# A change to a kernel

A Trainium2 kernel in Tile. Each change is traced through the code before it is run; then its result is given, and at the end why.

## The inputs

From the reference program:

~~~python
D_MODEL = 1024
BATCH = 1
SEQ = 512
DEPTH = 1
PLE_DIM = 256
EPS = 1e-6
SSD_HEADDIM = 64
SSD_INNER = D_MODEL
SSD_HEADS = SSD_INNER // SSD_HEADDIM
SSD_GROUPS = 2
SSD_STATE = 128
SSD_CONV = 4
SSD_CHUNK = 128
SSD_CONV_CH = SSD_INNER + 2 * SSD_GROUPS * SSD_STATE
CONF_CH = D_MODEL
CONF_KERNEL = 31
OFF_XBC = SSD_INNER
OFF_DT = OFF_XBC + SSD_CONV_CH
OFF_GLU = OFF_DT + SSD_HEADS
OFF_GATE = OFF_GLU + 2 * CONF_CH
N_IN = OFF_GATE + 2 * D_MODEL
N_GROUPS = 4
EXPERTS_PER_GROUP = 8
N_EXPERTS = N_GROUPS * EXPERTS_PER_GROUP
TOP_K = 2
D_EXPERT = 512
MOE_BLOCK = 256
kernel_name = 'hybrid_ssd_conformer_hmoe_block'
~~~

The reference program's inputs, by name, type and shape:

~~~text
x: float32 [1, 512, 1024]
p: float32 [1, 1, 512, 256]
norm_mix_g: float32 [1, 1024]
w_in: float32 [1, 1024, 6672]
ssd_conv_w: float32 [1, 4, 1536]
ssd_conv_b: float32 [1, 1536]
ssd_dt_bias: float32 [1, 16]
ssd_a_log: float32 [1, 16]
ssd_d: float32 [1, 16]
ssd_norm_g: float32 [1, 1024]
w_ssd_out: float32 [1, 1024, 1024]
conf_dw_w: float32 [1, 31, 1024]
conf_dw_b: float32 [1, 1024]
conf_ln_g: float32 [1, 1024]
conf_ln_b: float32 [1, 1024]
w_conf_out: float32 [1, 1024, 1024]
w_o: float32 [1, 1024, 1024]
norm_ffn_g: float32 [1, 1024]
router_group_w: float32 [1, 1024, 4]
router_group_b: float32 [1, 4]
router_expert_w: float32 [1, 1024, 32]
router_expert_b: float32 [1, 32]
expert_w_gate: float32 [1, 32, 1024, 512]
expert_w_up: float32 [1, 32, 1024, 512]
expert_w_down: float32 [1, 32, 512, 1024]
norm_ple_g: float32 [1, 1024]
w_ple_gate: float32 [1, 1024, 1024]
w_ple_proj: float32 [1, 256, 1024]
final_norm_g: float32 [1024]
~~~

## The kernel

This version passes the check below. Parts that the changes do not touch are left out, as marked.

~~~python
from collections import defaultdict
import math
from contextlib import ExitStack
import concourse.bass as bass
import concourse.tile as tile
from concourse import mybir
from concourse._compat import with_exitstack
F32 = mybir.dt.float32
F32R = mybir.dt.float32r
BF = mybir.dt.bfloat16
I32 = mybir.dt.int32
AF = mybir.ActivationFunctionType
OP = mybir.AluOpType
AX = mybir.AxisListType
D = 1024
T = 512
NT = T // 128
KD = D // 128
EPS = 1e-6
INNER = 1024
NH = 16
HD = 64
CONV_CH = 1536
OFF_XBC = INNER
OFF_DT = OFF_XBC + CONV_CH
OFF_GLU = OFF_DT + NH
OFF_GATE = OFF_GLU + 2 * D
NEXP = 32
NGRP = 4
PER = 8
DE = 512
SL = 64
ST = 32
QS = 4 * ST
PLE = 256
CK = 31
_CH = {}
# ... lines 38 to 42 left out
NCHAN = _o
NFIX = 4
PLAN = ["22 22", "22 211", "31 211", "22 211", "31 211", "22 211", "211"]
GROUPS = []
CAP = []
# ... lines 48 to 57 left out
RANK = [0] * NEXP
for _i, _b in enumerate(sorted(range(NEXP), key=lambda b: (b >= NFIX, -CAP[b], b))):
    RANK[_b] = _i
_CST = {}
PAGES = 11
BT = dict(room=8, raw=20, hi=1, page=1.27, mm=3.5, cap=5.0, sp=5, fill=[1.8, 0.9], late=[7, 2])
TUNE = dict(
# ... lines 65 to 76 left out
NCST = _o
class Parts:
    def __init__(self, tiles, n):
        self.tiles = tiles
        self.n = n
    def __getitem__(self, i):
        t = self.tiles[i[1] // self.n]
        return t[i[0], i[2]] if self.n == 1 else t[i[0], i[1] % self.n, i[2]]
class Timed:
    def __init__(self, eng, clock, cost):
        self.eng = eng
        self.clock = clock
        self.cost = cost
    def __getattr__(self, name):
        f = getattr(self.eng, name)
        def call(*a, **k):
            o = k["out"] if "out" in k else a[0] if a else None
            if o is not None and hasattr(o, "shape"):
                n = 1
                for v in o.shape[1:]:
                    n *= v
                self.clock[0] += self.cost(n, name)
            return f(*a, **k)
        return call
class Core:
    def __init__(self, nc):
        self.nc = nc
        self.pe = [0.0]
        self.dve = [0.0]
        self.vector = Timed(nc.vector, self.dve, lambda n, f: n / 960 + (0.13 if f == "scalar_tensor_tensor" else 0.07))
        self.tensor = Timed(nc.tensor, self.pe, lambda n, f: max(0.107, n / 2350))
    def __getattr__(self, name):
        return getattr(self.nc, name)
@with_exitstack
def tile_hybrid(ctx: ExitStack, tc: tile.TileContext, x, p, chan, rowv, rows, cst, w_in, w_ssd, w_conf, w_o,
                rw, eg, eu, ed, w_pg, w_pp, out, dbg=None):
    nc = Core(tc.nc)
    sb = ctx.enter_context(tc.tile_pool(name="sb", bufs=1))
    ps = ctx.enter_context(tc.tile_pool(name="ps", bufs=1, space=bass.MemoryType.PSUM))
    dr = ctx.enter_context(tc.tile_pool(name="dr", bufs=1, space=bass.MemoryType.DRAM))
    ctx.enter_context(tc.manual_schedule())
    def st(shape, dt, tag, bufs=1):
        return sb.tile(shape, dt, name=tag, tag=tag, bufs=bufs)
    def acc():
        return ps.tile([128, 512], F32, name="acc", tag="acc", bufs=6)
    def acc2():
        return ps.tile([128, 512], F32, name="acc2", tag="acc2", bufs=2)
    def mm(o, a, b, start, stop):
        nc.tensor.matmul(o, a, b, start=start, stop=stop)
        if b.dtype == F32:
            nc.pe[0] += max(0.1, 3 * o.shape[-1] / 2370)
    chv = st([128, NCHAN], F32, "chan")
    nc.gpsimd.dma_start(chv, chan)
    def ch(n, i, w=1):
        o = _CH[n][0]
        return chv[:, o + i:o + i + w]
    rwv = st([128, rowv.shape[1]], F32, "rowv")
    nc.gpsimd.dma_start(rwv, rowv.to_broadcast([128, rowv.shape[1]]))
    ident = st([128, 128], F32, "ident")
    nc.gpsimd.memset(ident, 0.0)
    nc.gpsimd.affine_select(out=ident, in_=ident, compare_op=OP.not_equal, fill=1.0, base=0,
                            pattern=[[-1, 128]], channel_multiplier=1)
    tri = st([128, 128], F32, "tri")
    nc.gpsimd.memset(tri, 1.0)
    nc.gpsimd.affine_select(out=tri, in_=tri, compare_op=OP.is_ge, fill=0.0, base=0,
                            pattern=[[1, 128]], channel_multiplier=-1)
    ones = st([128, 128], F32, "ones")
    nc.gpsimd.memset(ones, 1.0)
    identr = st([128, 128], F32R, "identr")
    nc.vector.tensor_copy(identr, ident)
    negm = st([128, 128], F32, "k2", 4)
    nc.gpsimd.memset(negm, 0.0)
    nc.gpsimd.affine_select(out=negm, in_=negm, compare_op=OP.is_ge, fill=-1e30, base=0,
                            pattern=[[1, 128]], channel_multiplier=-1)
    negr = st([128, 128], F32R, "negr")
    nc.vector.tensor_copy(negr, negm)
    def junk():
        return st([128, D], BF, "k2", 4)
    def mean_sq(ss, n, w):
        x = st([128, w], F32, "rsx", 2)
        nc.vector.tensor_scalar(x, ss, 1.0 / n, EPS, op0=OP.mult, op1=OP.add)
        return x
    def rstd_of(x, w):
        i = st([128, w], I32, "rsi")
        nc.vector.tensor_scalar(i, x.bitcast(I32), 1, None, op0=OP.logical_shift_right)
        nc.vector.tensor_scalar(i, i, -1.0, 1597463007.0, op0=OP.mult, op1=OP.add)
        nc.vector.tensor_scalar(x, x, -0.5, None, op0=OP.mult)
        r = st([128, w], F32, "rst", 3)
        y = i.bitcast(F32)
        t = st([128, w], F32, "rsx", 2)
        for _ in range(3):
            if w == 1:
                nc.vector.scalar_tensor_tensor(t, y, x, y, op0=OP.mult, op1=OP.mult)
            else:
                nc.vector.tensor_mul(t, y, y)
                nc.vector.tensor_mul(t, t, x)
            nc.vector.scalar_tensor_tensor(r, t, 1.5, y, op0=OP.add, op1=OP.mult)
            y = r
        return r
    def split_t(dsth, dstl, src, g):
        if g is not None:
            nc.scalar.activation(dsth, src, AF.Copy, scale=g)
            nc.vector.scalar_tensor_tensor(dstl, src, g, dsth, op0=OP.mult, op1=OP.subtract)
        else:
            nc.scalar.copy(dsth, src)
            nc.vector.tensor_sub(dstl, src, dsth)
    pend = {}
    def page(shape, dt, key):
        v = pend.pop(key, None)
        if v is None:
            v = st([128, 4 * T], dt, "w", PAGES)
            pend[key] = v[:, 2 * T:]
            v = v[:, :2 * T]
        return v.rearrange("p (a b) -> p a b", b=shape[2]) if len(shape) == 3 else v
    def pages(n, dt):
        k = object()
        return Parts([page([128, 2, T], dt, k) for _ in range(n)], 2)
    al = slice(None)
    LAG = TUNE["lag"]
    LEAD = TUNE["lead"]
    units = []
    loads = []
    jobs = defaultdict(list)
    state = {"pairs": 0, "n": 0, "load": 0, "room": 4, "split": 0, "lo": 0, "credit": 0, "top": 0}
    def load(src, wide):
        loads.append(dict(src=src, wide=wide))
        return loads[-1]
    def unit(src, mms, cost=0.0, plain=False):
        srcs = [] if src is None else src if isinstance(src, list) else [src]
        units.append(dict(lds=[load(s, plain) for s in srcs], mms=mms, cost=cost, plain=plain))
        return len(units) - 1
    def job(n, f, *a):
        jobs[n].append((f, a))
    tasks = []
    def task(early, late, cost, f, *a):
        tasks.append((early, late, cost, f, a))
    def pump():
        while state["load"] < len(loads):
# ... lines 215 to 218 left out
            if ld["wide"]:
                state["room"] -= 2
                ld["t"] = st([128] + list(src.shape[1:]), F32, "w", PAGES)
            else:
                state["room"] -= 1
                ld["t"] = page([128] + list(src.shape[1:]), F32, "raw")
            nc.sync.dma_start(ld["t"], src)
            state["load"] += 1
    def free(n):
        state["room"] += n
    def split_hi():
        n = state["split"]
        if n >= len(units):
            return False
        u = units[n]
        if u["lds"] and not u["plain"]:
            ld = u["lds"][0]
            if "t" not in ld:
                pump()
            if "t" not in ld:
                assert n >= NB
                return False
            u["raw"] = ld["t"]
            u["wh"], u["wl"] = [page(list(u["raw"].shape), F32R, n) for _ in range(2)]
            nc.scalar.copy(u["wh"], u["raw"])
        state["split"] += 1
        return True
    def split_lo():
        n = state["lo"]
        if n >= state["split"]:
            return
        state["lo"] += 1
        u = units[n]
        if u["lds"] and not u["plain"]:
            nc.vector.tensor_sub(u["wl"], u["raw"], u["wh"])
            free(1)
    def split():
        split_hi()
        split_lo()
    def issue(n):
        while jobs.get(n):
            f, a = jobs[n].pop(0)
            f(*a)
        balance()
    def mid():
        issue(state["n"] - 0.5)
    def fill_pe(n, room):
        while room > 0:
            t = min((t for t in tasks if t[0] <= n), key=lambda t: t[1], default=None)
            if t is None:
                return
            tasks.remove(t)
            state["credit"] -= t[2]
            room -= t[2]
            t[3](*t[4])
    def after(u):
# ... lines 275 to 278 left out
        state["credit"] = min(state["credit"] + BT["page"] * (2 if u["plain"] else 1) * len(u["lds"]) - u["cost"], BT["cap"])
        while True:
            t = min((t for t in tasks if t[0] <= n), key=lambda t: t[1], default=None)
            if t is None or (state["credit"] <= 0 and t[1] > n):
                break
            tasks.remove(t)
            state["credit"] -= t[2]
            t[3](*t[4])
    def step():
# ... lines 288 to 297 left out
        if u["plain"]:
            ws = [ld["t"] for ld in u["lds"]]
            u["mms"](ws)
            free(2 * len(ws))
        elif u["mms"] is not None:
            u["mms"](u["wh"], u["wl"])
        after(u)
    def run(upto=None):
        while state["n"] < (len(units) if upto is None else upto):
            step()
    def block(w, r0, nr, c0, ncol):
        return lambda: w[r0:r0 + nr, c0:c0 + ncol].rearrange("(k p) n -> p k n", p=128)
    P = {}
    def proj(key, w, c0, ah, alo):
        def mms(wh, wl):
            pt = acc()
            P[key] = pt
            for k in range(KD):
                if k == KD // 2:
                    mid()
                mm(pt, wh[:, k, :], ah[al, k, al], k == 0, False)
                mm(pt, wh[:, k, :], alo[al, k, al], False, False)
                mm(pt, wl[:, k, :], ah[al, k, al], False, k == KD - 1)
        return unit(block(w, 0, D, c0, 128), mms)
    def tokproj(key, w, ah, alo, n, done=None, pre=None):
        first = None
        for kb in range(4):
            def mms(wh, wl, kb=kb):
                if kb == 0:
                    P[key, n] = [acc() for _ in range(NT)]
                for c in range(NT):
                    cs = slice(c * 128, (c + 1) * 128)
                    for kk in range(2):
                        k = 2 * kb + kk
                        o = P[key, n][c]
                        mm(o, ah[al, k, cs], wh[:, kk, :], k == 0, False)
                        mm(o, ah[al, k, cs], wl[:, kk, :], False, False)
                        mm(o, alo[al, k, cs], wh[:, kk, :], False, k == KD - 1)
                    if kb == 3 and done is not None:
                        done(c)
            if kb == 3 and pre is not None:
                pre()
            i = unit(block(w, kb * 256, 256, n * 512, 512), mms)
            first = i if first is None else first
        return first
    xl, xn = [Parts([page([128, D], F32, "x") for _ in range(NT)], 1) for _ in range(2)]
    ss = st([128, NT], F32, "ss", 2)
    for c in range(NT):
        nc.sync.dma_start(xl[al, c, al], x[c * 128:(c + 1) * 128, :])
        nc.scalar.activation(junk(), xl[al, c, al], AF.Square, accum_out=ss[:, c:c + 1])
    uh = st([128, KD, T], F32R, "uh")
    ul = st([128, KD, T], F32R, "ul")
    def first_norm():
        pts = [acc() if k < 6 else acc2() for k in range(KD)]
        for c in (0, 1, 3, 2):
            if c in (0, 3):
                b = c // 2 * 2
                r = rstd_of(mean_sq(ss[:, b:b + 2], D, 2), 2)
            if c == 3:
                split_hi()
            if c == 2:
                nc.scalar.activation(xn[al, c, al], xl[al, c, al], AF.Copy, scale=r[:, 0:1])
            else:
                nc.vector.tensor_scalar(xn[al, c, al], xl[al, c, al], r[:, c % 2:c % 2 + 1], None, op0=OP.mult)
            for k in range(KD):
                nc.tensor.transpose(pts[k][:, c * 128:(c + 1) * 128], xn[al, c, slice(k * 128, (k + 1) * 128)], ident)
        split_lo()
        for k in range(KD):
            split_t(uh[:, k, :], ul[:, k, :], pts[k], ch("mix", k))
    cj = [None] * KD
    queues = []
    def fill(n):
        for i in range(n):
            if not queues:
                return
            q = queues[1 if i % 3 == 1 and len(queues) > 1 else 0]
            q.pop(0)()
            if not q:
                queues.remove(q)
    def balance():
        nc.dve[0] = max(nc.dve[0], nc.pe[0] - LAG)
        i = 0
        while queues and nc.dve[0] < nc.pe[0] + LEAD:
            q = queues[1 if i % 3 == 1 and len(queues) > 1 else 0]
            q.pop(0)()
            if not q:
                queues.remove(q)
            i += 1
    ln = {}
    def late():
        if "late" not in ln:
            t = pages(2, F32)
            ln["late"] = [t[al, i, al] for i in range(4)]
        return ln["late"]
    live = [0]
    def room_glu():
        while live[0] >= 3 and queues:
            fill(1)
        live[0] += 1
    def glu(j):
        nb = proj(("b", j), w_in, OFF_GLU + D + 128 * j, uh, ul)
        na = proj(("a", j), w_in, OFF_GLU + 128 * j, uh, ul)
        loc = {}
        def sig():
            g = st([128, CK - 1 + T], F32, "glu", 3)
            nc.gpsimd.memset(g[:, :CK - 1], 0.0)
            nc.scalar.activation(g[:, CK - 1:], P.pop(("b", j)), AF.Tanh, scale=0.5)
            loc["g"] = g
        def mul():
            g = loc["g"]
            nc.vector.scalar_tensor_tensor(g[:, CK - 1:], g[:, CK - 1:], 1.0, P.pop(("a", j)), op0=OP.add, op1=OP.mult)
            def first():
                c = st([128, T], F32, "cj", 9) if j < 6 else late()[j - 6]
                nc.scalar.activation(c, g[:, CK - 1:], AF.Identity, bias=ch("dwb", j),
                                     scale=ch("dww", CK * j + CK - 1))
                cj[j] = c
            def tap(i):
                c = cj[j]
                nc.vector.scalar_tensor_tensor(c, g[:, i:i + T], ch("dww", CK * j + i), c, op0=OP.mult, op1=OP.add)
                if i == CK - 2:
                    live[0] -= 1
                    if "sum" not in ln:
                        ln["sum"] = st([128, T], F32, "cj", 9)
                        nc.vector.tensor_copy(ln["sum"], c)
                    else:
                        nc.vector.tensor_add(ln["sum"], ln["sum"], c)
# ... lines 424 to 434 left out
    def xbc(j):
        n = proj(("x", j), w_in, OFF_XBC + 128 * j, uh, ul)
        loc = {}
        def head():
            a = st([128, T], F32, "k2", 4)
            nc.scalar.activation(a, P["x", j], AF.Identity, bias=ch("c4b", j), scale=ch("c4w", 4 * j + 3))
            loc["a"] = a
        def conv():
            pt = P.pop(("x", j))
            a = loc["a"]
            for i in range(3):
                s = 3 - i
                nc.vector.scalar_tensor_tensor(a[:, s:], pt[:, :T - s], ch("c4w", 4 * j + i), a[:, s:],
                                               op0=OP.mult, op1=OP.add)
                fill(1)
        def silu():
            a = loc["a"]
            loc["d"] = a if j < 8 else bt[:, j - 8, :] if j < 10 else ct[:, j - 10, :]
            nc.scalar.activation(loc["d"], a, AF.Silu)
        def trans():
            if not xs:
                xs.extend(pages(2, F32) for _ in range(2))
            tp = acc()
            for c in range(NT):
                nc.tensor.transpose(tp[:, c * 128:(c + 1) * 128], loc["d"][:, c * 128:(c + 1) * 128], ident)
            loc["t"] = tp
        def out_():
            v = loc["t"].rearrange("p (c n) -> p c n", n=128)
            if j < 8:
                for i, t in enumerate(xs[j // 4].tiles):
                    nc.scalar.copy(t[:, :, (j % 4) * 128:(j % 4 + 1) * 128], v[:, 2 * i:2 * i + 2, :])
            else:
                nc.scalar.copy(btok[:, :, j - 8, :], v)
        job(n + 1, head)
        job(n + 1, conv)
        job(n + 2, silu)
        if j < 10:
            job(n + 3, trans)
            job(n + 3, out_)
        return n
    z = st([128, NT, D], F32, "Z")
    def z_quarter(i):
        pt = [None, None]
        def mms(kb, wh, wl):
            if kb == 0:
                pt[:] = [acc(), acc()]
            for c in range(NT):
                if c == 2:
                    mid()
                cs = slice(c * 128, (c + 1) * 128)
                o = pt[c // 2][:, (c % 2) * 256:(c % 2 + 1) * 256]
                for kk in range(4):
                    k = 4 * kb + kk
                    mm(o, uh[al, k, cs], wh[:, kk, :], k == 0 and c % 2 == 0, False)
                    mm(o, uh[al, k, cs], wl[:, kk, :], False, False)
                    mm(o, ul[al, k, cs], wh[:, kk, :], False, k == KD - 1 and c % 2 == 1)
        def epi(b):
            nc.scalar.activation(z[:, 2 * b:2 * b + 2, i * 256:(i + 1) * 256],
                                 pt[b].rearrange("p (c n) -> p c n", n=256), AF.Silu)
        for kb in range(2):
            n = unit(block(w_in, kb * 512, 512, i * 256, 256), lambda wh, wl, kb=kb: mms(kb, wh, wl))
        for b in range(2):
            job(n + 1, epi, b)
    dtw = st([128, KD, 16], F32, "k2", 4)
    nc.gpsimd.dma_start(dtw, w_in[:, OFF_DT:OFF_DT + 16].rearrange("(k p) n -> p k n", p=128))
    S = {}
    W = [128, NT, 16]
    def sm(n, b=1):
        return st(W, F32, n, b)
    def dtw_split():
        dtp = st([128, KD, 2, 16], F32R, "m", 2)
        nc.scalar.copy(dtp[:, :, 0, :], dtw)
        nc.vector.tensor_sub(dtp[:, :, 1, :], dtw, dtp[:, :, 0, :])
        S["dtp"] = dtp
    def dt0():
        dtp = S.pop("dtp")
        pt = acc()
        for k in range(KD):
            w = dtp[:, k].rearrange("p a n -> p (a n)")
            mm(pt[:32], w, uh[:, k, :], k == 0, False)
            mm(pt[:32], w, ul[:, k, :], False, k == KD - 1)
        dh = st([32, T], F32, "hm")
        nc.scalar.copy(dh, pt[:32])
        sel2 = st([32, 16], F32, "sel2")
        nc.vector.tensor_add(sel2, ident[:32, :16], ident[:32, 16:32])
        S.update(dh=dh, sel2=sel2)
    def dt1():
        p2 = acc()
        for c in range(NT):
            mm(p2[:, c * 16:(c + 1) * 16], S["dh"][:, c * 128:(c + 1) * 128], S["sel2"], True, True)
        raw = sm("et")
        nc.vector.tensor_add(raw, p2[:, :64].rearrange("p (c n) -> p c n", n=16), rwv[:, None, 0:16].to_broadcast(W))
        e = sm("dtx", 4)
        nc.scalar.activation(e, raw, AF.Abs)
        nc.scalar.activation(e, e, AF.Exp, scale=-1.0)
        ea = st([128, 16], F32, "ea")
        nc.scalar.activation(ea, rwv[:, 16:32], AF.Exp)
        S.update(raw=raw, e=e, ea=ea)
    def dt2():
        raw, e = S["raw"], S["e"]
        q = sm("dtx", 4)
        nc.vector.tensor_scalar(q, e, 2.0, None, op0=OP.add)
        nc.vector.reciprocal(q, q)
        s = sm("dtx", 4)
        nc.vector.tensor_mul(s, e, q)
        s2 = sm("dtx", 4)
        nc.vector.tensor_mul(s2, s, s)
        a = sm("nac")
        nc.vector.tensor_scalar(a, s2, 1.0 / 17, 1.0 / 15, op0=OP.mult, op1=OP.add)
        for m in (13, 11, 9, 7, 5, 3, 1):
            nc.vector.tensor_mul(a, a, s2)
            nc.vector.tensor_scalar(a, a, 1.0 / m, None, op0=OP.add)
        nc.vector.tensor_mul(a, a, s)
        nc.vector.tensor_scalar(raw, raw, 0.0, None, op0=OP.max)
        dt = sm("dt")
# ... lines 550 to 559 left out
    def dt3():
        dta = S["dta"]
        fl = dta.rearrange("p c n -> p (c n)")
        pc = acc()
        mm(pc[:, :64], tri, fl, True, True)
        mm(pc[:, 64:128], ones, fl, True, True)
        ph = acc()
        for c in range(NT):
            mm(ph[:16, c * 128:(c + 1) * 128], dta[:, c, :], tri, True, True)
        S.update(pc=pc, ph=ph)
    def dt4():
# ... lines 571 to 592 left out
    def r3(v):
        return v.rearrange("p (h q) -> p h q", q=HD)
    B8 = [128, 8, HD]
    C = [dict() for _ in range(NT)]
    def ssd_cb(c):
        cs = slice(c * 128, (c + 1) * 128)
        pcb = acc()
        for g in range(2):
            mm(pcb[:, g * 128:(g + 1) * 128], bt[:, g, cs], ct[:, g, cs], True, True)
        cb = st([128, 2, 128], F32, "cb", 2)
        nc.scalar.copy(cb, pcb[:, :256].rearrange("p (g n) -> p g n", n=128))
        C[c]["cb"] = cb
    def ssd_decay(c, q):
        cs = slice(c * 128, (c + 1) * 128)
        pg = acc()
        mm(pg, identr, negr[:, None, :].to_broadcast([128, 4, 128]), True, False)
        for i in range(4):
            hh = 4 * q + i
# ... lines 611 to 617 left out
    def ssd_mix(c, q):
        m = C[c]["m", q]
        g = q // 2
        nc.vector.tensor_tensor(m, m, C[c]["cb"][:, g:g + 1, :].to_broadcast([128, 4, 128]), op=OP.mult)
    def ssd_diag(c, q):
        if q % 2 == 0:
            C[c]["py", q // 2] = acc2()
        for i in range(4):
            hh = 4 * q + i
            mm(C[c]["py", q // 2][:, (hh % 8) * 64:(hh % 8 + 1) * 64], C[c]["m", q][:, i, :],
               xs[hh // 8][al, c, slice((hh % 8) * 64, (hh % 8 + 1) * 64)], True, True)
    def ssd_skip(c):
        y = st([128, D], F32, "k4", 2)
        for g in range(2):
            gs = slice(g * 512, (g + 1) * 512)
            nc.vector.tensor_tensor(r3(y[:, gs]), r3(xs[g][al, c, al]),
                                    rwv[:, 32 + 8 * g:40 + 8 * g, None].to_broadcast(B8), op=OP.mult)
        C[c]["y"] = y
    def ssd_sum(c, g):
        gs = slice(g * 512, (g + 1) * 512)
        nc.vector.tensor_add(C[c]["y"][:, gs], C[c]["y"][:, gs], C[c].pop(("py", g)))
    def ssd_off(c, g):
        cs = slice(c * 128, (c + 1) * 128)
        po = acc()
        mm(po, ct[:, g, cs], prev[g], True, True)
        t = st([128, T], F32, "k2", 4)
        for i in range(8):
            nc.scalar.activation(t[:, i * HD:(i + 1) * HD], po[:, i * HD:(i + 1) * HD], AF.Copy,
                                 scale=S["et"][:, c, 8 * g + i:8 * g + i + 1])
        C[c]["off", g] = t
    def ssd_add(c, g):
        gs = slice(g * 512, (g + 1) * 512)
        nc.vector.tensor_add(C[c]["y"][:, gs], C[c]["y"][:, gs], C[c].pop(("off", g)))
    def ssd_state(c, g):
        xw = st([128, T], F32, "k2", 4)
        for i in range(8):
            nc.scalar.activation(xw[:, i * HD:(i + 1) * HD], xs[g][al, c, slice(i * HD, (i + 1) * HD)], AF.Copy,
                                 scale=S["wd"][:, c, 8 * g + i:8 * g + i + 1])
        C[c]["xw", g] = xw
    def ssd_carry(c, g):
        pst = acc()
        mm(pst, btok[:, c, g, :], C[c].pop(("xw", g)), True, True)
        if c == 0:
            prev[g] = st([128, T], F32, f"prev{g}")
            nc.scalar.copy(prev[g], pst)
        else:
            nw = prev[g]
            nc.vector.tensor_tensor(r3(nw), r3(nw), S["cd"][:, c, g * 8:(g + 1) * 8, None].to_broadcast(B8), op=OP.mult)
            nc.vector.tensor_add(nw, nw, pst)
    def ssd_gate(c):
        y = C[c]["y"]
        nc.vector.tensor_mul(y, y, z[:, c, :])
    def ssd_sq(c):
        s1 = st([128, 1], F32, "ss1", 2)
        nc.scalar.activation(junk(), C[c]["y"], AF.Square, accum_out=s1)
        C[c]["r"] = rstd_of(mean_sq(s1, INNER, 1), 1)
    def ssd_scale(c):
        nc.scalar.activation(C[c]["y"], C[c]["y"], AF.Copy, scale=C[c]["r"])
    def ssd_norm(c, k2):
# ... lines 677 to 681 left out
        pt = acc()
        for kk in range(4):
            k = 4 * k2 + kk
            nc.tensor.transpose(pt[:, kk * 128:(kk + 1) * 128], y[:, k * 128:(k + 1) * 128], ident)
        for kk in range(4):
            k = 4 * k2 + kk
            split_t(yhl["h"][al, k, cs], yhl["l"][al, k, cs], pt[:, kk * 128:(kk + 1) * 128], ch("ssdg", k))
    class Late:
        def __init__(self, key):
            self.key = key
        def __getitem__(self, i):
            return yhl[self.key][i]
# ... lines 694 to 711 left out
    def step_jobs(js):
        for o, f, a in sorted(js, key=lambda j: j[0]):
            job(o, f, *a)
    m1 = []
    def gate_sig1(j):
        if j < 2:
            m1.append(st([128, T], F32, "cj", 9))
        elif j == 2:
            t = pages(2, F32)
            m1.extend(t[al, i, al] for i in range(4))
        elif j == 6:
            m1.extend(late()[2:])
        nc.scalar.activation(m1[j], P.pop(("g", j)), AF.Tanh, scale=0.5)
    def gate_mul(j):
        nc.vector.scalar_tensor_tensor(m1[j], m1[j], 1.0, P.pop(("o", j)), op0=OP.add, op1=OP.mult)
    gc = {}
    def gate_sig2(j):
        if not gc:
            gc["t"] = st([128, KD, T], F32, "Z")
        nc.scalar.activation(gc["t"][:, j, :], P.pop(("g2", j)), AF.Tanh, scale=0.5)
    def gate_conv(j):
        n = proj(("g2", j), w_in, OFF_GATE + D + 128 * j, uh, ul)
        job(n + 1, gate_sig2, j)
    def gate_ssd(j):
        n = proj(("g", j), w_in, OFF_GATE + 128 * j, uh, ul)
        job(n + 1 if j < 2 else max(n + 1, XD + 0.5), gate_sig1, j)
    def ssd_out(j):
        n = proj(("o", j), w_ssd, 128 * j, Late("h"), Late("l"))
        job(n + 1, gate_mul, j)
        if j == KD - 1:
            job(n, free, 2)
    KIND = {"g": gate_ssd, "c": gate_conv, "u": glu, "o": ssd_out, "x": xbc, "z": z_quarter}
    seq = TUNE["seq"].split()
    at = {}
    n = 0
    for w in seq:
        at[w] = n
        n += {"z": 2, "u": 2}.get(w[0], 1) if w not in ("ssd", "ln") else 0
    f0, NLN = at["ssd"], at["ln"]
    ZD = max(at["z%d" % i] for i in range(4)) + 1
    def halve():
        nc.vector.tensor_scalar(ch("dww", 0, KD * CK), ch("dww", 0, KD * CK), 0.5, None, op0=OP.mult)
# ... lines 754 to 758 left out
    XD = math.ceil(max(j[0] for j in js if j[1] in (ssd_diag, ssd_skip)))
# ... lines 760 to 766 left out
    def ln0():
        while queues:
            fill(2)
        pm = acc()
        mm(pm, ones, ln["sum"], True, True)
        ln["pm"] = pm
    def ln1(j):
        nc.vector.scalar_tensor_tensor(cj[j], ln["pm"], -1.0 / D, cj[j], op0=OP.mult, op1=OP.add)
        t = ln["sum"] if j == 0 else st([128, T], F32, "k2", 4)
        nc.scalar.activation(t, cj[j], AF.Square)
        ln["sq", j] = t
    def ln_add(j):
        if j == 0:
            ln["pv"] = acc()
        t = ln.pop(("sq", j))
        for c in range(NT):
            mm(ln["pv"][:, c:c + 1], t[:, c * 128:(c + 1) * 128], ones[:, 0:1], j == 0 and c == 0,
               j == KD - 1 and c == NT - 1)
    def ln2():
        r = rstd_of(mean_sq(ln["pv"][:, :NT], D, NT), NT)
        t = st([128, NT, 128], F32, "hm")
        w = [128, NT, 128]
        nc.vector.tensor_tensor(t, ident[:, None, :].to_broadcast(w), r[:, :, None].to_broadcast(w), op=OP.mult)
        ln["rd"] = t
    def ln_rs():
        ln["rs"] = acc()
        mm(ln["rs"], ones, ln["rd"].rearrange("p c n -> p (c n)"), True, True)
    cm = {}
    def ln3(j):
# ... lines 796 to 809 left out
    def mix_out(j):
        if not mx:
            mx["h"] = st([128, KD, T], F32R, "uh")
            mx["l"] = st([128, KD, T], F32R, "ul")
        sg = gc["t"][:, j, :]
        nc.vector.scalar_tensor_tensor(sg, sg, 1.0, P.pop(("c", j)), op0=OP.add, op1=OP.mult)
        nc.vector.tensor_add(sg, sg, m1[j])
        split_t(mx["h"][al, j, al], mx["l"][al, j, al], sg, 0.5)
# ... lines 818 to 823 left out
        pt = []
# ... lines 825 to 847 left out
        def __init__(self, key):
            self.key = key
        def __getitem__(self, i):
            return mx[self.key][i]
    hh_ = {}
    def load_h():
        h = st([128, NT, D], F32, "Z")
        for c in range(NT):
            nc.sync.dma_start(h[:, c, :], x[c * 128:(c + 1) * 128, :])
        hh_["h"] = h
    pj = {}
    def p_load():
        pj["p"] = page([128, NT, PLE], F32, "p")
        nc.gpsimd.dma_start(pj["p"], p.rearrange("(c t) n -> t c n", t=128))
    def p_tr(k):
        pt = acc()
        for c in range(NT):
            nc.tensor.transpose(pt[:, c * 128:(c + 1) * 128], pj["p"][:, c, k * 128:(k + 1) * 128], ident)
        if k == 0:
            pj["h"], pj["l"] = [page([128, 2, T], F32R, "ph") for _ in range(2)]
        split_t(pj["h"][:, k, :], pj["l"][:, k, :], pt, None)
    def p_mm(c, wh, wl):
        pj["s"] = pt = acc()
        cs = slice(c * 128, (c + 1) * 128)
        for k in range(2):
            mm(pt, pj["h"][:, k, cs], wh[:, k, :], k == 0, False)
            mm(pt, pj["h"][:, k, cs], wl[:, k, :], False, False)
            mm(pt, pj["l"][:, k, cs], wh[:, k, :], False, k == 1)
    def p_out(n, c):
        if c % 2 == 0:
            pj["o", n, c // 2] = page([128, 2, T], F32, "po")
        nc.scalar.activation(pj["o", n, c // 2][:, c % 2, :], pj.pop("s"), AF.Copy, scale=0.5)
    NO = len(units)
# ... lines 881 to 883 left out
    NB = len(units)
    for i in range(4, 0, -1):
        job(NB - i, free, 2 if i > 1 else BT["raw"] - BT["room"] - 6)
    def add_h(c, n):
        hv = hh_["h"][:, c, n * 512:(n + 1) * 512]
        nc.vector.tensor_add(hv, hv, P["o2", n][c])
    R = {}
    def rout_load():
        gf = st([128, D], F32, "bt")
        nc.gpsimd.dma_start(gf, rows[0:1, :].to_broadcast([128, D]))
        rws = st([128, KD, 36], F32, "glu", 3)
        nc.gpsimd.dma_start(rws, rw.rearrange("(k p) n -> p k n", p=128))
        R.update(gf=gf, rws=rws)
    def rout_scale():
        rws = R["rws"]
        nc.vector.tensor_tensor(rws, rws, ch("ffng", 0, KD)[:, :, None].to_broadcast([128, KD, 36]), op=OP.mult)
        R["ss"] = st([128, NT, 2], F32, "ss", 2)
        R["pl"] = acc2()
    def rout_sq(c, n):
        hv = hh_["h"][:, c, n * 512:(n + 1) * 512]
        j = st([128, 512], BF, "k2", 4)
        nc.scalar.activation(j, hv, AF.Square, accum_out=R["ss"][:, c, n:n + 1])
    def rout_tr(c, n):
        hv = hh_["h"][:, c, n * 512:(n + 1) * 512]
        pt = acc()
        for k in range(4):
            nc.tensor.transpose(pt[:, k * 128:(k + 1) * 128], hv[:, k * 128:(k + 1) * 128], ident)
        t = st([128, 4, 128], F32, "k2", 4)
        nc.scalar.copy(t, pt.rearrange("p (k n) -> p k n", n=128))
        R["t", c, n] = t
    def rout_mm(c, n):
        t = R.pop(("t", c, n))
        for k in range(4):
            mm(R["pl"][:, c * 36:(c + 1) * 36], t[:, k, :], R["rws"][:, 4 * n + k, :],
               n == 0 and c == 0 and k == 0, n == 1 and c == NT - 1 and k == 3)
    def rout_ms():
        R["x"] = mean_sq(R["ss"][:, :, 0], D, NT)
    def rout_g(c, n):
        ns = slice(n * 512, (n + 1) * 512)
        t = st([128, 512], F32, "cj", 9)
        nc.vector.tensor_mul(t.rearrange("t (k p) -> t p k", k=KD),
                             hh_["h"][:, c, ns].rearrange("t (p k) -> t p k", k=KD),
                             R["gf"][:, ns].rearrange("t (p k) -> t p k", k=KD))
        R["g", c, n] = t
    def rout_tok(c):
        add_h(c, 1)
        rout_sq(c, 1)
        rout_g(c, 1)
        if c > 1:
            rout_mm(c - 2, 1)
        if c:
            rout_tr(c - 1, 1)
    def table(f):
        nc.scalar.activation(st([128, 1], F32, "ss1", 2), ones[:, 0:1], f)
    banks = []
    CS = {}
    def rout_small():
        for t in ("prev1", "hm", "prev0"):
            banks.append([st([128, 512], F32, t), 0])
        CS["t"] = small([128, NCST])
        nc.gpsimd.dma_start(CS["t"], cst)
        CS["zero"] = small([128, 1])
        for n, v in (("tri", tri), ("ones", ones)):
            CS[n] = st([128, 128], BF, "dtx", 4)
            nc.vector.tensor_copy(CS[n], v)
        nc.gpsimd.memset(CS["zero"], 0.0)
    def cs_(n):
        o, w = _CST[n]
        return CS["t"][:, o:o + w]
    def small(shape):
        n = 1
        for v in shape[1:]:
            n *= v
        b = next(b for b in banks if b[1] + n <= 512)
        v = b[0][:shape[0], b[1]:b[1] + n]
        b[1] += n
        if len(shape) == 3:
            v = v.rearrange("p (a b) -> p a b", b=shape[2])
        elif len(shape) == 4:
            v = v.rearrange("p (a b c) -> p a b c", b=shape[2], c=shape[3])
        return v
    job(NO, rout_load)
# ... lines 966 to 975 left out
    G = {}
    def weights(w, b):
        if b < NFIX:
            v = w[b]
        else:
            if b not in G:
                G[b] = nc.sync.value_load(R["eid"][0:1, b:b + 1], min_val=0, max_val=NEXP - 1)
            v = w[bass.ds(G[b], 1)].rearrange("o a n -> (o a) n")
        return v.rearrange("(p k) n -> p k n", p=128)
    XT = {}
    HT = {}
    PG = {}
    PY = {}
    GW = {gi: QS * len(g) for gi, g in enumerate(GROUPS)}
    def strips(o, a, ws, quad, start, stop):
        for (b, j0, ns), w in zip(quad, ws):
            for j in range(j0, j0 + ns):
                js = slice(j * ST, (j + 1) * ST)
                nc.tensor.matmul(o[js], a[:, js], w, start=start, stop=stop)
    def gu_unit(gi, q, i, kp):
        quad = GROUPS[gi][q]
        def mms(ws):
            if kp == 0:
                PG[gi, q, i] = acc()
            for kk in range(4):
                k = 4 * kp + kk
                strips(PG[gi, q, i], XT[gi, k // 2][:, k % 2, q * QS:(q + 1) * QS], [w[:, kk, :] for w in ws], quad,
                       k == 0, k == KD - 1)
        return unit([lambda b=m[0]: weights((eg, eu)[i], b)[:, 4 * kp:4 * kp + 4, :] for m in quad], mms, BT["mm"],
                    True)
    def d_unit(gi, q, fp):
        quad = GROUPS[gi][q]
        def mms(ws):
            if fp == 0:
                PY[gi, q] = [acc2(), acc2()]
            for f in (2 * fp, 2 * fp + 1):
                for n in range(2):
                    strips(PY[gi, q][n], HT[gi, q][:, f, :], [w[:, f % 2, n * 512:(n + 1) * 512] for w in ws], quad,
                           f == 0, f == 3)
        return unit([lambda b=m[0]: weights(ed, b)[:, 2 * fp:2 * fp + 2, :] for m in quad], mms, BT["mm"], True)
    def hid_act(gi, q):
        t = st([128, DE], F32, "k2", 4)
        nc.scalar.activation(t, PG.pop((gi, q, 0)), AF.Silu)
        HT[gi, q] = t
    def hid_mul(gi, q):
        t = st([128, DE], F32, "k2", 4)
        nc.vector.tensor_mul(t.rearrange("s (f p) -> s p f", f=4), HT[gi, q].rearrange("s (p f) -> s p f", f=4),
                             PG.pop((gi, q, 1)).rearrange("s (p f) -> s p f", f=4))
        HT[gi, q] = t
    def hid_tr(gi, q):
        pt = acc()
        for f in range(4):
            nc.tensor.transpose(pt[:, f * 128:(f + 1) * 128], HT[gi, q][:, f * 128:(f + 1) * 128], ident)
        t = st([128, 4, QS], F32, "m", 2)
        nc.scalar.copy(t, pt.rearrange("p (f s) -> p f s", s=QS))
        HT[gi, q] = t
    def one_hot(gi):
        if gi == 0:
            G["ohs"] = st([128, 2, NT, 2 * QS], F32R, "w", PAGES)
        return G["ohs"][:, gi % 2]
    def hot(gi, q):
        if q == 0:
            G["oh", gi] = one_hot(gi)
        for b, j0, ns in GROUPS[gi][q]:
            r = ns * ST
            o = q * QS + j0 * ST
            nc.vector.tensor_tensor(G["oh", gi][:, :, o:o + r], cs_("slot")[:, None, :r].to_broadcast([128, NT, r]),
                                    R["pos"][:, :, b:b + 1].to_broadcast([128, NT, r]), op=OP.is_equal)
    def hot_first(c):
        if c == 0:
            G["oh", 0] = one_hot(0)
        w = [128, 4, 2 * ST]
        nc.vector.tensor_tensor(G["oh", 0][:, c].rearrange("p (j s) -> p j s", s=2 * ST),
                                cs_("slot")[:, None, :2 * ST].to_broadcast(w),
                                R["pos"][:, c, :4, None].to_broadcast(w), op=OP.is_equal)
    def disp_mm(gi, kp, pt, a):
        w = GW[gi]
        for kk in range(2):
            k = 2 * kp + kk
            for c in range(NT):
                mm(pt[:, kk * w:(kk + 1) * w], R[("u2h", "u2l")[a]][:, c, k * 128:(k + 1) * 128],
                   G["oh", gi][:, c, :w], a == 0 and kk == 0 and c == 0, a == 1 and kk == 1 and c == NT - 1)
    def disp_out(gi, kp, pt):
        w = GW[gi]
        t = st([128, 2, w], F32, "cj", 9)
        nc.scalar.copy(t, pt[:, :2 * w].rearrange("p (k s) -> p k s", k=2))
        XT[gi, kp] = t
    def disp(gi, kp):
        pt = acc()
        for a in range(2):
            disp_mm(gi, kp, pt, a)
        disp_out(gi, kp, pt)
    def back(gi, q):
        oh = G["oh", gi]
        po = acc()
        for c in range(NT):
            mm(po[:, c * 128:(c + 1) * 128], oh[:, c, q * QS:(q + 1) * QS], identr, True, True)
        t = st([128, T], F32R, "glu", 3)
        nc.scalar.copy(t, po)
# ... lines 1075 to 1086 left out
    def y_hi(gi, q, n):
        if n == 0:
            G["y", gi, q] = [st([128, D], F32R, t, b) for t, b in ((("ct", 1), ("btok", 1)), (("k4", 2), ("bt", 1)))[q]]
        ns = slice(n * 512, (n + 1) * 512)
        nc.scalar.activation(G["y", gi, q][0][:, ns], PY[gi, q][n], AF.Copy, scale=G["gt", gi, q])
    def y_lo(gi, q, n):
        a, b = G["y", gi, q]
        ns = slice(n * 512, (n + 1) * 512)
        nc.vector.scalar_tensor_tensor(b[:, ns], PY[gi, q][n], G["gt", gi, q], a[:, ns], op0=OP.mult, op1=OP.subtract)
    def combine(gi, c, n):
        po = acc()
        nq = len(GROUPS[gi])
        for q in range(nq):
            for a in range(2):
                mm(po, G["oht", gi, q][:, c * 128:(c + 1) * 128], G["y", gi, q][a][:, n * 512:(n + 1) * 512],
                   q == 0 and a == 0, q == nq - 1 and a == 1)
        hv = hh_["h"][:, c, n * 512:(n + 1) * 512]
        nc.vector.tensor_add(hv, hv, po)
    def p_unit(n):
        def mms(wh, wl):
            for c in range(NT):
                p_mm(c, wh, wl)
                p_out(n, c)
        return unit(lambda: w_pp.rearrange("(k p) n -> p k n", p=128)[:, :, n * 512:(n + 1) * 512], mms, 5.5)
    def fill_now(room):
        fill_pe(state["n"], room)
# ... lines 1113 to 1161 left out
    NC = len(units)
    E = {}
    def e_sq(c, n):
        hv = hh_["h"][:, c, n * 512:(n + 1) * 512]
        j = st([128, 512], BF, "k2", 4)
        nc.scalar.activation(j, hv, AF.Square, accum_out=E["ss"][:, c, n:n + 1])
    def e_rstd(cs):
        t = st([128, len(cs)], F32, "dt")
        nc.vector.scalar_tensor_tensor(t, E["ss"][:, cs[0]:cs[-1] + 1, 1], 1.0 / D, E["x"][:, cs[0]:cs[-1] + 1],
                                       op0=OP.mult, op1=OP.add)
        return rstd_of(t, len(cs))
    def e_ms():
        E["x"] = st([128, NT], F32, "dtA")
        nc.vector.tensor_scalar(E["x"], E["ss"][:, :, 0], 1.0 / D, EPS, op0=OP.mult, op1=OP.add)
    def e_all():
        e_ms()
        E["r"] = st([128, NT], F32, "et")
        nc.vector.tensor_scalar(E["r"], e_rstd(range(NT)), 0.5, None, op0=OP.mult)
    def e_tr(k):
        if k == 0:
            E["h"] = st([128, KD, T], F32R, "uh")
            E["l"] = st([128, KD, T], F32R, "ul")
        pt = acc()
        for c in range(NT):
            nc.tensor.transpose(pt[:, c * 128:(c + 1) * 128], hh_["h"][:, c, k * 128:(k + 1) * 128], ident)
        split_t(E["h"][:, k, :], E["l"][:, k, :], pt, ch("pleg", k))
    def e_mm(o, c, k, wh, wl):
        cs = slice(c * 128, (c + 1) * 128)
        mm(o, E["h"][:, k, cs], wh, k == 0, False)
        mm(o, E["h"][:, k, cs], wl, False, False)
        mm(o, E["l"][:, k, cs], wh, False, k == KD - 1)
    def e_gate(c, n, pt, cols=slice(0, 512)):
        sg = st([128, T], F32, "k2", 4)[:, cols]
        nc.scalar.activation(sg, pt, AF.Tanh, scale=E["r"][:, c:c + 1])
        nc.vector.scalar_tensor_tensor(sg, sg, 1.0, pj["o", n, c // 2][:, c % 2, cols], op0=OP.add, op1=OP.mult)
        hv = hh_["h"][:, c, n * 512 + cols.start:n * 512 + cols.stop]
        nc.vector.tensor_add(hv, hv, sg)
    def e_gain(c):
        E["o", c] = page([128, D], F32, "eo")
        ns = slice(0, 512)
        nc.gpsimd.tensor_mul(E["o", c][:, ns], hh_["h"][:, c, ns], E["gf"][:, ns])
    def e_out(c, r):
        o = E["o", c]
# ... lines 1205 to 1216 left out
        def first(wh, wl):
            if kb == 0:
                P["pg", 0] = [acc() for _ in range(NT)]
            for c in range(NT):
                for kk in range(2):
                    e_mm(P["pg", 0][c], c, 2 * kb + kk, wh[:, kk, :], wl[:, kk, :])
# ... lines 1223 to 1226 left out
            def prod(c, cols):
                pt = acc()[:, cols]
                for k in range(KD):
                    wh, wl = E["w", k // 2]
                    e_mm(pt, c, k, wh[:, k % 2, cols], wl[:, k % 2, cols])
                return pt
# ... lines 1233 to 1250 left out
    NE = len(units)
# ... lines 1252 to 1280 left out
    def half(t, c, n):
        return t[:, c].rearrange("t (k p) -> t k p", k=KD)[:, :, n * 64:(n + 1) * 64]
# ... lines 1283 to 1286 left out
    def u2_lo(n, c):
        t = R.pop(("g", c, n)).rearrange("t (k p) -> t k p", k=KD)
        nc.vector.scalar_tensor_tensor(half(R["u2l"], c, n), t, rs[:, c:c + 1], half(R["u2h"], c, n),
                                       op0=OP.mult, op1=OP.subtract)
    lg = small([128, NT, 36])
    nc.vector.tensor_tensor(lg, R["pl"][:, :NT * 36].rearrange("p (c n) -> p c n", n=36),
                            rs[:, :, None].to_broadcast([128, NT, 36]), op=OP.mult)
    nc.vector.tensor_tensor(lg, lg, rwv[:, None, 48:84].to_broadcast([128, NT, 36]), op=OP.add)
    desc = cs_("desc")[:, None, :]
    def argmax1(v, n):
        w = [128, NT, n]
        mx_ = small([128, NT, 1])
        nc.vector.tensor_reduce(mx_, v, axis=AX.X, op=OP.max)
        e = small(w)
        nc.vector.tensor_tensor(e, v, mx_.to_broadcast(w), op=OP.is_equal)
        nc.vector.tensor_tensor(e, e, desc[:, :, PER - n:].to_broadcast(w), op=OP.mult)
        m2 = small([128, NT, 1])
        nc.vector.tensor_reduce(m2, e, axis=AX.X, op=OP.max)
        nc.vector.tensor_tensor(e, e, m2.to_broadcast(w), op=OP.is_equal)
        return mx_, e
# ... lines 1307 to 1329 left out
    for c in range(NT):
        o = pp[:, c * NEXP:(c + 1) * NEXP]
        mm(o, CS["tri"], asg[:, c, :], True, c == 0)
        for b in range(c):
            mm(o, CS["ones"], asg[:, b, :], False, b == c - 1)
# ... lines 1335 to 1343 left out
    def order0():
        pc = acc()
        for c in range(NT):
            mm(pc[:, :NEXP], CS["ones"], asg[:, c, :], c == 0, c == NT - 1)
        R["pc"] = pc
# ... lines 1349 to 1361 left out
    def order2():
        pe_ = acc()
        mm(pe_[:, :NEXP], cs_("eid")[:NEXP].to_broadcast([NEXP, 128]), R["perm"][:NEXP, :NEXP], True, True)
        mm(pe_[:, NEXP:2 * NEXP], R["col"][:NEXP].to_broadcast([NEXP, 128]), R["perm"][:NEXP, :NEXP], True, True)
        R["pe"] = pe_
    def order3():
        eidf = small([128, NEXP])
        nc.vector.tensor_copy(eidf, R["pe"][:, :NEXP])
        eid = st([1, NEXP], I32, "wd")
        nc.vector.tensor_copy(eid, eidf[0:1])
        over = small([128, NEXP])
        nc.vector.tensor_sub(over, R["pe"][:, NEXP:2 * NEXP], cs_("cap"))
        R.update(eid=eid, eidf=eidf, over=over)
# ... lines 1375 to 1386 left out
        nc.vector.tensor_tensor(g8, s1h, w1.to_broadcast(W8), op=OP.mult)
        nc.vector.tensor_tensor(ein2, s2h, w2.to_broadcast(W8), op=OP.mult)
# ... lines 1389 to 1391 left out
    def order5():
        pt = acc()
        for c in range(NT):
            nc.tensor.transpose(pt[:N2, c * 128:(c + 1) * 128], pw[:, c, :], ident)
        pwt = st([N2, T], F32, "k2", 4)
        nc.scalar.copy(pwt, pt[:N2])
        R["pwt"] = pwt
    def order6():
        po = acc()
        for c in range(NT):
            mm(po[:, c * N2:(c + 1) * N2], R["pwt"][:, c * 128:(c + 1) * 128], R["perm"], True, True)
        R["po"] = po
    def order7():
        pov = R["po"][:, :NT * N2].rearrange("p (c n) -> p c n", n=N2)
        pos = small([128, NT, NEXP])
        nc.vector.tensor_copy(pos, pov[:, :, :NEXP])
        R["pos"] = pos
        gat = st([128, NT, 2, NEXP], F32R, "cb", 2)
        nc.vector.tensor_copy(gat[:, :, 0], pov[:, :, NEXP:])
        nc.vector.tensor_sub(gat[:, :, 1], pov[:, :, NEXP:], gat[:, :, 0])
        R["gat"] = gat
    def order8():
        ext = small([128, NEXP])
        nc.vector.tensor_scalar(ext, R["over"], 0.0, None, op0=OP.is_gt)
        for i in range(1, T // SL):
            nc.vector.scalar_tensor_tensor(ext, R["over"], 32.0 * SL * i, ext, op0=OP.is_gt, op1=OP.add)
        tot = small([128, 1])
        nc.vector.tensor_reduce(tot, ext, axis=AX.X, op=OP.add)
        ntot = st([1, 1], I32, "cd")
        nc.vector.tensor_copy(ntot, tot[0:1])
        icnt = small([128, 1])
        nc.vector.memset(icnt, 0.0)
        R.update(ext=ext, ntot=ntot, icnt=icnt)
    state["top"] = NE
    for i, f in enumerate((order0, order4, order1, order2, order3, order5, order6, order7, order8)):
        job(NB + (i + 1) // 2, f)
    pts = [acc() for _ in range(4)]
    for a in range(2):
        for k in range(4):
            disp_mm(0, k, pts[k], a)
    for k in range(4):
        disp_out(0, k, pts[k])
        if k % 2:
            step()
# ... lines 1436 to 1440 left out
    with tc.For_i(0, n_ext):
# ... lines 1442 to 1482 left out
            nc.vector.tensor_scalar(oh[:, c, :], cs_("slot")[:, :SL], pcol[:, c:c + 1], None, op0=OP.is_equal)
# ... lines 1484 to 1493 left out
        for c in range(NT):
            mm(po[:SL, c * 128:(c + 1) * 128], oh[:, c, :], identr, True, True)
        oht = st([SL, T], F32R, "glu", 3)
        nc.scalar.copy(oht, po[:SL])
# ... lines 1498 to 1502 left out
        nc.vector.tensor_add(gt, gt, pg[:SL, 1:2])
        def piece(w, shape, r0):
            t = st(shape, F32, "k4", 2)
            v = w[bass.ds(ereg, 1)].rearrange("o a n -> (o a) n")
            v = v.rearrange("(k p) n -> p k n", p=128) if w is ed else v.rearrange("(p k) n -> p k n", p=128)
            nc.sync.dma_start(t, v[:, r0:r0 + shape[1], :])
            v = t.rearrange("p k n -> p (k n)")
            r = []
# ... lines 1511 to 1529 left out
        pt = acc()
        for i, v in enumerate(gu):
            for f in range(4):
                mm(pt[:, i * 256 + f * 64:i * 256 + (f + 1) * 64], v[:, f * 128:(f + 1) * 128], cs_("i2"), True, True)
        hd = st([128, 4, SL], F32, "k2", 4)
        nc.scalar.activation(hd, pt[:, :256].rearrange("p (f s) -> p f s", s=SL), AF.Silu)
# ... lines 1536 to 1539 left out
        py = [acc2(), acc2()]
# ... lines 1541 to 1568 left out
    E["gf"] = st([128, D], F32, "bt")
    nc.gpsimd.dma_start(E["gf"], rows[1:2, :].to_broadcast([128, D]))
    for k in range(4):
        e_tr(k)
# ... lines 1573 to 1582 left out
_INS = ["x", "p", "chan", "rowv", "rows", "cst", "w_in", "w_ssd_out", "w_conf_out", "w_o", "rw", "eg", "eu", "ed",
        "w_ple_gate", "w_ple_proj"]
def layout(i):
    import numpy as np
    def cols(v, w):
        v = np.asarray(v)
        return v.reshape(-1, 128, *v.shape[1:]).swapaxes(0, 1).reshape(128, w)
    a = {}
    a["x"] = np.asarray(i["x"])[0]
    a["p"] = np.asarray(i["p"])[0, 0]
    parts = [("mix", i["norm_mix_g"][0]), ("c4w", np.asarray(i["ssd_conv_w"])[0].T), ("c4b", i["ssd_conv_b"][0]),
             ("ssdg", i["ssd_norm_g"][0]), ("dww", np.asarray(i["conf_dw_w"])[0].T), ("dwb", i["conf_dw_b"][0]),
             ("lng", i["conf_ln_g"][0]), ("lnb", i["conf_ln_b"][0]), ("pleg", i["norm_ple_g"][0]),
             ("ffng", i["norm_ffn_g"][0])]
    a["chan"] = np.concatenate([cols(v, _CH[n][1]) for n, v in parts], axis=1)
    a["rowv"] = np.concatenate([np.asarray(i[n])[0] for n in ("ssd_dt_bias", "ssd_a_log", "ssd_d", "router_group_b",
                                                             "router_expert_b")])[None]
    a["rows"] = np.stack([np.asarray(i["norm_ffn_g"])[0], np.asarray(i["final_norm_g"])])
# ... lines 1601 to 1603 left out
    def put(n, v):
        o, w = _CST[n]
        c[:len(v), o:o + w] = v
    put("slot", np.tile(np.arange(1, 2 * SL + 1), (128, 1)))
    put("desc", np.tile(np.arange(PER, 0, -1), (128, 1)))
    put("sel", p64[:, None] % NEXP == e32[None])
    put("rank", np.where(p64[:, None] // NEXP == p64[None] // NEXP, np.array(RANK)[p64 % NEXP][None], -1))
    put("addv", np.tile(31 - e32 + np.where(e32 < NFIX, (NFIX - e32) * 65536, 0), (128, 1)))
    put("cap", np.tile([32 * (c + 1) - 0.5 + (65536 * (NFIX - b) if b < NFIX else 0) for b, c in enumerate(CAP)],
                       (128, 1)))
    put("cap0", np.tile(CAP, (128, 1)))
# ... lines 1615 to 1618 left out
    a["rw"] = np.concatenate([np.asarray(i["router_group_w"])[0], np.asarray(i["router_expert_w"])[0]], axis=1)
    for n, s in (("w_in", "w_in"), ("w_ssd_out",) * 2, ("w_conf_out",) * 2, ("w_o",) * 2, ("eg", "expert_w_gate"),
                 ("eu", "expert_w_up"), ("ed", "expert_w_down"), ("w_ple_gate",) * 2, ("w_ple_proj",) * 2):
        a[n] = np.asarray(i[s])[0]
    return {n: np.ascontiguousarray(a[n]) for n in _INS}
def kernel(**inputs):
    import concourse.bacc as bacc
    from concourse.bass_utils import run_bass_kernel_spmd
    arrays = layout(inputs)
    nc = bacc.Bacc("TRN2", target_bir_lowering=False, num_devices=1)
    args = [nc.dram_tensor(n, arrays[n].shape, mybir.dt.from_np(arrays[n].dtype), kind="ExternalInput").ap()
            for n in _INS]
    args.append(nc.dram_tensor("out", (T, D), F32, kind="ExternalOutput").ap())
    with tile.TileContext(nc) as tc:
        tile_hybrid(tc, *args)
    r = run_bass_kernel_spmd(nc, [arrays], core_ids=[0])
    return r.results[0]["out"].reshape(1, T, D)
~~~

## The check

Each version is built for the chip and then run in the instruction-level simulator with its race detector on. The run must end, and the outputs must be finite and agree with the reference within bounds. A version can fail by a data race, a semaphore race, a deadlock, NaN or inf, wrong values, a read of memory that it has not written, or a refusal by the build. The simulator fills memory that was never written with NaN and refuses most reads of bytes that still belong to an earlier tile. Tile gives a tile its slot at its first write; tiles of one tag take their slots in the order in which the code first writes them, while other ready work may be reordered; a deadlock over slots is found when the kernel is built. The race detector takes semaphore waits and drains, with what follows from them, as order. Queue order serves between TensorE's matmuls and transposes, except in the row-tile case below; on another engine it does not order a compute instruction's write after an earlier compute instruction's read, whatever the distance. It also counts as data races, when nothing orders them, two engines on one PSUM bank and 32-partition quadrant, reads included; two matmuls from different row tiles of one tiling mode into one bank and quadrant; and two Pool instructions in which different Q7 cores both read or both write the same 16 partitions, the cores being counted from each operand's start partition. A wait on an engine's compute instruction covers its earlier compute instructions. Most reads of SBUF or PSUM bytes last written under another tensor's name are refused, padding included.

## Change 1, to the kernel above

~~~diff
--- before.py
+++ after.py
@@ -126,12 +126,10 @@
         if b.dtype == F32:
             nc.pe[0] += max(0.1, 3 * o.shape[-1] / 2370)
     chv = st([128, NCHAN], F32, "chan")
-    nc.gpsimd.dma_start(chv, chan)
     def ch(n, i, w=1):
         o = _CH[n][0]
         return chv[:, o + i:o + i + w]
     rwv = st([128, rowv.shape[1]], F32, "rowv")
-    nc.gpsimd.dma_start(rwv, rowv.to_broadcast([128, rowv.shape[1]]))
     ident = st([128, 128], F32, "ident")
     nc.gpsimd.memset(ident, 0.0)
     nc.gpsimd.affine_select(out=ident, in_=ident, compare_op=OP.not_equal, fill=1.0, base=0,
@@ -150,6 +148,13 @@
                             pattern=[[1, 128]], channel_multiplier=-1)
     negr = st([128, 128], F32R, "negr")
     nc.vector.tensor_copy(negr, negm)
+    nc.gpsimd.dma_start(chv, chan)
+    nc.gpsimd.dma_start(rwv, rowv.to_broadcast([128, rowv.shape[1]]))
+    def warm(n, pt=None):
+        pt = acc() if pt is None else pt
+        for _ in range(n):
+            nc.tensor.matmul(pt, identr, identr[:, None, :].to_broadcast([128, pt.shape[1] // 128, 128]), start=True,
+                             stop=True)
     def junk():
         return st([128, D], BF, "k2", 4)
     def mean_sq(ss, n, w):
@@ -349,11 +354,13 @@
     ul = st([128, KD, T], F32R, "ul")
     def first_norm():
         pts = [acc() if k < 6 else acc2() for k in range(KD)]
+        warm(12, pts[7])
         for c in (0, 1, 3, 2):
             if c in (0, 3):
                 b = c // 2 * 2
                 r = rstd_of(mean_sq(ss[:, b:b + 2], D, 2), 2)
             if c == 3:
+                warm(8, pts[7][:, 256:])
                 split_hi()
             if c == 2:
                 nc.scalar.activation(xn[al, c, al], xl[al, c, al], AF.Copy, scale=r[:, 0:1])
@@ -496,7 +503,7 @@
         for b in range(2):
             job(n + 1, epi, b)
     dtw = st([128, KD, 16], F32, "k2", 4)
-    nc.gpsimd.dma_start(dtw, w_in[:, OFF_DT:OFF_DT + 16].rearrange("(k p) n -> p k n", p=128))
+    nc.scalar.dma_start(dtw, w_in[:, OFF_DT:OFF_DT + 16].rearrange("(k p) n -> p k n", p=128))
     S = {}
     W = [128, NT, 16]
     def sm(n, b=1):
~~~

### Trace

1. The hunks in order.
   - Hunk 1 removes the Pool-queue loads of `chv` and `rwv` from the top of the setup.
   - Hunk 2 issues them after `negr` is built. It also defines `warm`, F32R matmuls of `identr` against a broadcast of itself.
   - Hunk 3 calls `warm(12, pts[7])` and, at `c == 3`, `warm(8, pts[7][:, 256:])`. Both touch one `acc2` bank.
   - Hunk 4 moves the `dtw` load (tag `k2`, 4 slots) from the Pool queue to the ACT queue.

2. Does anything read `chv` or `rwv` between the old and new places? The lines there build `ident`, `tri`, `ones`, `identr`, `negm` and `negr`, and `ch` is only defined. First readers shown are `ch("mix", k)` inside `first_norm`, `halve`, and `rwv[:, None, 0:16]` in `dt1`, all traced later. The write precedes each reader, and Tile derives the wait. Both tiles have tags of their own with one slot, so the later first write displaces nobody. Closed.

3. Pool neighbours: the two DMAs now follow the `affine_select` on `negm`. They write `chv` and `rwv`, not `negm`, and no Pool compute pair became newly adjacent on shared data.

4. Is `warm` a legal matmul? `pt` is `[128,512]` F32 and `pt.shape[1] // 128` is 4, so the moving operand is `[128,4,128]` F32R. `ssd_decay` has the same form: `mm(pg, identr, negr[:, None, :].to_broadcast([128, 4, 128]), True, False)`. In `back`, `identr` is itself the moving operand of an F32R matmul. Output is 512 fp32, 2 KiB, exactly one bank. For the second call the slice has 256 columns, giving 256 moving columns, from byte 1024 to 2047 of the bank. `identr` is written by `nc.vector.tensor_copy(identr, ident)` before any call, under its own tag. Legal and initialised.

5. Does the second `warm` destroy results? The loop runs c = 0, 1, 3, 2.
   - c = 0 transposes to `pts[7]` columns 0–127.
   - c = 1 writes 128–255.
   - At c = 3, before its transposes, `warm` writes 256–511.
   - Then c = 3 writes 384–511, and c = 2 writes 256–383.
   
   Every column that `warm` touches is overwritten afterwards, and columns 0–255 keep their data. `start=True` clears written-bits over the whole bank, but the Trainium skill's PSUM page says only the bits are cleared, not the bytes. `split_t` reads bytes.

6. Could the transposes add onto the identity that `warm` left, since its columns' bits are set? An fp32 transpose without a first flag would accumulate there. The printed code bears on that: `trans` takes `tp = acc()` from six rotating banks that `proj` has filled with matmul sums, and transposes into them without clearing; `rout_tr` and `hid_tr` do likewise. An accumulating transpose would make those values wrong, yet the version is stated to agree with the reference. So the transpose overwrites, and identity residue cannot survive.

7. Order on `pts[7]`: `warm` and the transposes are all TensorE, all with 128-row operands, hence one row tile, where queue order serves. ACT and DVE read `pts[k]` only after the loop, with a wait on the last transpose. No other engine touches this bank in between.

8. Slots of `acc2`: `pts[7]` is now first written before `pts[6]`. The tag has two slots and the printed code shows no earlier `acc2` tile, so neither write waits. Both are released by `split_t`; the next `acc2` users come far later. PE waits only for `identr`, which depends on Pool and DVE setup. No cycle.

9. `warm` goes through `Timed`, so `nc.pe` grows by 12 × 512/2350 plus 8 × 256/2350, wait: the floor is 0.107, and 256/2350 is 0.109, so the sum is 2.61 + 0.87 = 3.5. `balance` may then pop taps at other points. Does that threaten order? Taps keep queue order, `room_glu` holds three `glu` buffers at most, and `ln0` drains the queues. `nc.dve[0] = max(nc.dve[0], nc.pe[0] - LAG)` absorbs a lagging DVE clock. The sequence and LAG are left out, so a changed `w`-page order through `late()` is not excluded. Nothing printed shows one failing.

10. `dtw` on ACT: `k2` first writes are `negm`, four `junk`, then `dtw`. By order, `negm` takes slot 0, junk 0–2 slots 1–3, junk 3 slot 0 after `negr` is copied, `dtw` slot 1 after junk 0. The ACT queue issues the DMA after its own four Squares, which wait only for `x` loads on the sync queue. Waiting for junk 0's completion concerns an earlier ACT instruction, so no loop arises. F32 to F32 involves no cast, which the skill's DMA page would reserve to the Pool queue; a plain load from ACT is allowed. The reader `dtw_split` gets Tile's DMA wait.

11. No fault follows from the printed lines. The riskiest new access is `warm(8, pts[7][:, 256:])` in a bank holding two finished transposes; the order `(0, 1, 3, 2)` closes it. A small residue remains from the shifted clock. The forecast is a pass.

Verdict before the run: it passes the check (chance of passing: 90 in 100).

### Result

The version passed the check. It also gave the right result on a Trainium2 chip.

## Why change 1 passed

A near version deadlocked:

~~~text
DeadlockException: Deadlock detected!
Tile glu_1013 (needed by I-1014, InstMemset from kernel.py::409) is waiting for a slot of tag 'glu' (without tag= or offset=, a tile's tag is its name) of pool 'sb' (bufs=3); all of that tag's slots are held by glu_407, glu_516, glu_751.
Tile acc_192 (needed by I-193, InstMatmult from kernel.py::99) is waiting for a slot of tag 'acc' (without tag= or offset=, a tile's tag is its name) of pool 'ps' (bufs=6); all of that tag's slots are held by acc_132, acc_133, acc_134, acc_135, acc_136, acc_137.
If the tiles on a line above must be live at the same time, raise bufs= for their tag or give some of them another tag.
[cut]
~~~

From that version to this one:

~~~diff
--- before.py
+++ after.py
@@ -151,8 +151,9 @@
     nc.gpsimd.dma_start(chv, chan)
     nc.gpsimd.dma_start(rwv, rowv.to_broadcast([128, rowv.shape[1]]))
-    def warm(n):
-        pt = acc()
+    def warm(n, pt=None):
+        pt = acc() if pt is None else pt
         for _ in range(n):
-            nc.tensor.matmul(pt, identr, identr[:, None, :].to_broadcast([128, 4, 128]), start=True, stop=True)
+            nc.tensor.matmul(pt, identr, identr[:, None, :].to_broadcast([128, pt.shape[1] // 128, 128]), start=True,
+                             stop=True)
     def junk():
         return st([128, D], BF, "k2", 4)
@@ -353,6 +354,6 @@
     ul = st([128, KD, T], F32R, "ul")
     def first_norm():
-        warm(12)
         pts = [acc() if k < 6 else acc2() for k in range(KD)]
+        warm(12, pts[7])
         for c in (0, 1, 3, 2):
             if c in (0, 3):
@@ -360,5 +361,5 @@
                 r = rstd_of(mean_sq(ss[:, b:b + 2], D, 2), 2)
             if c == 3:
-                warm(4)
+                warm(8, pts[7][:, 256:])
                 split_hi()
             if c == 2:
~~~

The easiest place to break is the second `warm`, in the middle of `first_norm`. There the `acc` tiles `pts[0]` to `pts[5]` hold all six slots (`bufs=6`), and `split_t` reads them only after the loop.

The near version's `warm(4)` took a fresh `pt = acc()`. The message shows `acc_192`, needed by `InstMatmult`, waiting while `acc_132` to `acc_137` hold the tag: six tiles, likely `pts[0]` to `pts[5]`. Their release needs the `c == 3` and `c == 2` transposes, which the code issues on TensorE after that matmul, so neither side moves. The `glu_1013` line is likely a consequence.

`warm(8, pts[7][:, 256:])` asks for no slot; it writes a tile already held. The order `(0, 1, 3, 2)` keeps the data right: columns 0–255 hold finished transposes outside the slice, and 384–511, then 256–383, are overwritten later. `start=True` clears written-bits over the bank, not data, as the Trainium skill's PSUM page states.

The deciding rule, that a new tile waits until a slot of its tag is released, comes from the message. The correct chip run supports the overwrite as well.

The trace in hindsight. Step 5 decided the values and step 8 the slots. Step 8 counted only `acc2`; the trace never said that `acc` is full at the second call, which is what the near version's message exposes.

Step 10 is false in "which wait only for `x` loads": by its own count the fourth junk takes slot 0 and must also wait until `negr` has been copied from `negm`. The conclusion that no loop arises survives.

Step 6 argued from other transposes in passing code, without seeing their flags. Step 9 left the changed clock open because the sequence and LAG are not printed; its 3.5 recounts correctly as 2.61 + 0.87. The result settles both doubts for this version.

To carry over. When filler matmuls are added while a loop holds every slot of a PSUM tag, check whether they request a new tile of that tag before the loop's releases. If they reuse a live tile, check that each column they write holds nothing yet needed and is rewritten before any read, and, since `start=True` clears written-bits over the whole bank, that no accumulation in that bank is unfinished.
